# A change to a kernel

A Trainium2 kernel in Tile. Each change is traced through the code before it is run; then its result is given, and at the end why.

## The inputs

From the reference program:

~~~python
D_MODEL = 1024
BATCH = 1
SEQ = 512
DEPTH = 1
DEC_BATCH = 1
DEC_SEQ = 512
PAST_LEN = 128
MIX_W = D_MODEL
POOL_W = MIX_W // 2
POOL_WINDOWS = (2, 4, 8, 16)
N_POOL_GROUPS = len(POOL_WINDOWS)
POOL_GC = POOL_W // N_POOL_GROUPS
N_HEADS = 8
QK_NOPE = 64
QK_ROPE = 32
QK_DIM = QK_NOPE + QK_ROPE
V_DIM = 64
ATT_W = N_HEADS * V_DIM
Q_LORA = 384
KV_LORA = 256
ROPE_BASE = 10000.0
Q_BLOCK = 128
ATTN_SCALE = 1.0 / math.sqrt(QK_DIM)
IN_W = POOL_W + Q_LORA + KV_LORA + QK_ROPE
D_FF = int(math.ceil(D_MODEL * 8 / 3 / 256) * 256)
PLE_DIM = 256
EPS = 1e-6
kernel_name = "hybrid_pool_mla_encoder"
_drawn_inputs = setup_inputs
def setup_inputs(seed: int = 0) -> dict:
    key = jax.random.key(seed)
    ks = jax.random.split(key, 24)
    f = jnp.float32
    def nrm(k, shape, fan_in):
        return jax.random.normal(k, shape, f) * (fan_in ** -0.5)
    def gain(k, shape):
        return 1.0 + 0.1 * jax.random.normal(k, shape, f)
    L = DEPTH
    return {
        "x_prompt": jax.random.normal(ks[0], (BATCH, SEQ, D_MODEL), f),
        "x_sample": jax.random.normal(ks[1], (DEC_BATCH, DEC_SEQ, D_MODEL), f),
        "p_prompt": jax.random.normal(ks[2], (DEPTH, BATCH, SEQ, PLE_DIM), f),
        "p_sample": jax.random.normal(ks[3], (DEPTH, DEC_BATCH, DEC_SEQ, PLE_DIM), f),
        "ln1": gain(ks[4], (L, D_MODEL)),
        "w_in": nrm(ks[5], (L, D_MODEL, IN_W), D_MODEL),
        "w_pool": nrm(ks[6], (L, N_POOL_GROUPS, POOL_GC, POOL_GC), POOL_GC),
        "pool_scale": gain(ks[7], (L, POOL_W)),
        "q_a_norm": gain(ks[8], (L, Q_LORA)),
        "w_qb": nrm(ks[9], (L, Q_LORA, N_HEADS * QK_DIM), Q_LORA),
        "kv_a_norm": gain(ks[10], (L, KV_LORA)),
        "w_kvb": nrm(ks[11], (L, KV_LORA, N_HEADS * (QK_NOPE + V_DIM)), KV_LORA),
        "q_norm": gain(ks[12], (L, QK_DIM)),
        "k_norm": gain(ks[13], (L, QK_DIM)),
        "w_o": nrm(ks[14], (L, MIX_W, D_MODEL), MIX_W),
        "ln2": gain(ks[15], (L, D_MODEL)),
        "w_gate": nrm(ks[16], (L, D_MODEL, D_FF), D_MODEL),
        "w_up": nrm(ks[17], (L, D_MODEL, D_FF), D_MODEL),
        "w_down": nrm(ks[18], (L, D_FF, D_MODEL), D_FF),
        "ple_norm": gain(ks[19], (L, D_MODEL)),
        "w_ple_gate": nrm(ks[20], (L, D_MODEL, D_MODEL), D_MODEL),
        "w_ple_proj": nrm(ks[21], (L, PLE_DIM, D_MODEL), PLE_DIM),
    }
def setup_inputs(seed=0):
    import zlib
    import numpy as np
    out = dict(_drawn_inputs(seed))
    spreads = {}
    factors = {'q_a_norm': 8.0,
     'kv_a_norm': 6.068,
     'q_norm': 8.0,
     'k_norm': 8.0,
     'ple_norm': 19.616,
     'pool_scale': 3.946,
     'ln2': 2.917}
    for name, (base, spread) in spreads.items():
        noise = np.random.default_rng([zlib.crc32(name.encode()), seed]).standard_normal(out[name].shape)
        drawn = base * np.exp(spread * noise) if base else spread * noise
        out[name] = __import__('jax').numpy.asarray(drawn.astype(out[name].dtype))
    for name, factor in factors.items():
        out[name] = (out[name] * factor).astype(out[name].dtype)
    return out
~~~

## The kernel

This version passes the check below.

~~~python
import math
from contextlib import ExitStack
import numpy as np
import concourse.bass as bass
import concourse.bacc as bacc
import concourse.tile as tile
from concourse import mybir
from concourse.bass_utils import run_bass_kernel_spmd
from concourse._compat import with_exitstack
F32 = mybir.dt.float32
F32R = mybir.dt.float32r
AF = mybir.ActivationFunctionType
ALU = mybir.AluOpType
AX = mybir.AxisListType
P = 128
T = 512
NT = T // P
D = 1024
KD = D // P
NG = 4
WINDOWS = (2, 4, 8, 16)
PAD = 8
H = 8
NOPE = 64
ROPE = 32
HR = ROPE // 2
QK = NOPE + ROPE
VD = 64
QL = 384
KVL = 256
CKR = KVL + ROPE
FF = 2816
NF = FF // P
FC = 2
EPS = 1e-6
HG = 4
BUFS = {"A": 20, "QK": 8, "V": 4, "PT": 4, "W": 8, "R": 2, "F": 12, "G": 3}
C_ID = 0
C_COS = C_ID + P
C_SIN = C_COS + NT * HR
C_NSIN = C_SIN + NT * HR
C_EDGE = C_NSIN + NT * HR
C_END = C_EDGE + NG * 16
G_LN1, G_LN2, G_PLE, G_QA, G_KVA, G_PS, G_QN, G_KN, G_END = 0, 8, 16, 24, 27, 29, 33, 34, 35
@with_exitstack
def hybrid_layer(ctx: ExitStack, tc: tile.TileContext, a: dict, out: bass.AP):
    nc = tc.nc
    pool = ctx.enter_context(tc.tile_pool(name="sb", bufs=1))
    psum = ctx.enter_context(tc.tile_pool(name="ps", bufs=8, space=bass.MemoryType.PSUM))
    serial = [0]
    def nm(s):
        serial[0] += 1
        return f"{s}{serial[0]}"
    def sbuf(s, tag, shape, dt):
        return pool.tile([P] + shape, dt, tag=tag, name=nm(s), bufs=BUFS[tag])
    def At(s, tag="A", dt=F32R):
        return sbuf(s, tag, [2, T], dt)
    def Ft(s):
        return sbuf(s, "F", [T], F32)
    PSUM_BUFS = {"s": 3, "y": 1, "pt": 2, "g": 2}
    turn = [0, 0]
    LO = ["dve", "pool"]
    def Ps(s, tag=None):
        if tag is None:
            tag = ALL_BANKS[turn[0] * 3 % 8]
            turn[0] += 1
        return psum.tile([P, T], F32, tag=tag, name=nm(s), bufs=PSUM_BUFS[tag])
    def col(s, n=16, bufs=8):
        return pool.tile([P, n], F32, tag=f"c{n}", name=nm(s), bufs=bufs)
    def split(hi, lo, src, hi_eng="act", lo_eng="dve"):
        if hi_eng == "act":
            nc.scalar.activation(hi, src, AF.Copy)
        else:
            nc.vector.tensor_copy(hi, src)
        eng = nc.gpsimd if lo_eng == "pool" else nc.vector
        eng.tensor_tensor(lo, src, hi.bitcast(F32), op=ALU.subtract)
    def split_scaled(dst, src, g, rows=P):
        nc.scalar.activation(dst[:rows, 0, :], src, AF.Copy, scale=g)
        nc.vector.scalar_tensor_tensor(dst[:rows, 1, :], src, g, dst[:rows, 0, :].bitcast(F32),
                                       op0=ALU.mult, op1=ALU.subtract)
    def load(src, n=D, tag="R"):
        raw = sbuf("raw", tag, [D], F32)
        nc.sync.dma_start(raw[:, :n], src)
        return raw
    def weight(src, n=D, tag="W", hi="act", lo=None):
        raw = load(src, n)
        if lo is None:
            turn[1] += 1
            lo = LO[turn[1] % len(LO)]
        w = [sbuf("wh", tag, [D], F32R), sbuf("wl", tag, [D], F32R)]
        split(w[0][:, :n], w[1][:, :n], raw[:, :n], hi, lo)
        return w
    def mm3(ps, lhs, rhs, first, last):
        nc.tensor.matmul(ps, lhs[0], rhs[0], start=first, stop=False)
        nc.tensor.matmul(ps, lhs[0], rhs[1], start=False, stop=False)
        nc.tensor.matmul(ps, lhs[1], rhs[0], start=False, stop=last)
    def act(t, sl=slice(0, T), rows=P):
        return t[:rows, 0, sl], t[:rows, 1, sl]
    def cols(w, i, n=P):
        return w[0][:, i:i + n], w[1][:, i:i + n]
    def tok(t):
        return slice(t * P, (t + 1) * P)
    cst = pool.tile([P, C_END], F32, name="cst")
    gain = pool.tile([P, G_END], F32, name="gain")
    rg = pool.tile([P, 2, ROPE], F32, name="rg")
    ones = pool.tile([P, P], F32, name="ones")
    neghalf = pool.tile([P, 16], F32, name="neghalf")
    nc.sync.dma_start(gain, a["gains"])
    nc.vector.memset(ones, 1.0)
    nc.vector.memset(neghalf, -0.5)
    ident = cst[:, C_ID:C_ID + P]
    def gcol(c, rows=P):
        return gain[:rows, c:c + 1]
    def rsqrt(base, n, name):
        r = col(name)
        nc.gpsimd.tensor_tensor(r[:, :n], base, neghalf[:, :n], op=ALU.pow)
        return r
    def norm_columns(sq):
        ps = Ps("st", "g")
        for t in range(NT):
            nc.tensor.matmul(ps[:, t:t + 1], sq[:, tok(t)], ones[:, 0:1], start=True, stop=True)
        base = col("base")
        nc.vector.tensor_scalar(base[:, :NT], ps[:, :NT], 1.0 / D, EPS, op0=ALU.mult, op1=ALU.add)
        return rsqrt(base[:, :NT], NT, "r")
    def norm_rows(r):
        diag = Ft("diag")
        for t in range(NT):
            nc.vector.tensor_scalar(diag[:, tok(t)], ident, r[:, t:t + 1], None, op0=ALU.mult)
        ps = Ps("rb", "g")
        nc.tensor.matmul(ps, ones, diag, start=True, stop=True)
        return ps
    cos = cst[:, C_COS:C_COS + NT * HR].rearrange("p (t i) -> p t i", i=HR)
    sin = cst[:, C_SIN:C_SIN + NT * HR].rearrange("p (t i) -> p t i", i=HR)
    nsin = cst[:, C_NSIN:C_NSIN + NT * HR].rearrange("p (t i) -> p t i", i=HR)
    cc = pool.tile([P, 2, NT, ROPE], F32, name="cc")
    ss = pool.tile([P, 2, NT, ROPE], F32, name="ss")
    def tables():
        nc.sync.dma_start(cst, a["consts"])
        nc.sync.dma_start(rg.rearrange("p a b -> p (a b)"), a["rope_gains"].partition_broadcast(P))
        for j in range(2):
            g1 = rg[:, j:j + 1, 0:HR].broadcast_to([P, NT, HR])
            g2 = rg[:, j:j + 1, HR:ROPE].broadcast_to([P, NT, HR])
            nc.vector.tensor_tensor(cc[:, j, :, 0:HR], cos, g1, op=ALU.mult)
            nc.vector.tensor_tensor(cc[:, j, :, HR:ROPE], cos, g2, op=ALU.mult)
            nc.vector.tensor_tensor(ss[:, j, :, 0:HR], nsin, g2, op=ALU.mult)
            nc.vector.tensor_tensor(ss[:, j, :, HR:ROPE], sin, g1, op=ALU.mult)
    def square_sum(acc, x, first, eng):
        if first:
            nc.scalar.activation(acc, x, AF.Square)
        else:
            sq = Ft("sq")
            nc.scalar.activation(sq, x, AF.Square)
            eng.tensor_tensor(acc, acc, sq, op=ALU.add)
    class Seq:
        pass
    seqs = [Seq(), Seq()]
    s0, s1 = seqs
    for s, q in enumerate(seqs):
        q.s, q.heads, q.ys = s, {}, []
    ALL_BANKS = [tag for tag, n in PSUM_BUFS.items() for _ in range(n)]
    def gained(q, k, x):
        g = At("gx", "A" if q is s0 else "QK")
        split_scaled(g, x, gcol(G_LN1 + k))
        q.gx.append(g)
    def latents():
        w_cq = []
        for q in seqs:
            q.gx, q.x = [], []
        for k2 in range(KD // 2):
            if k2 == 1:
                tables()
            ws = a["w_cq"][:, k2 * 2 * QL:(k2 + 1) * 2 * QL]
            for q in seqs:
                x = sbuf("x", "V" if q is s0 else "PT", [2, T], F32)
                if k2 == 0 and q is s0:
                    nc.sync.dma_start(x[:, 0, :], a["xT"][q.s, :, 0, :])
                    w_cq.append(weight(ws, 2 * QL, lo="dve"))
                    nc.sync.dma_start(x[:, 1, :], a["xT"][q.s, :, 1, :])
                else:
                    nc.sync.dma_start(x, a["xT"][q.s, :, 2 * k2:2 * k2 + 2, :])
                for i in range(2):
                    gained(q, 2 * k2 + i, x[:, i, :])
                    q.x.append(x[:, i, :])
            if k2:
                w_cq.append(weight(ws, 2 * QL, lo="pool" if k2 == 3 else "dve"))
        def product(n, src, per, name, ws=None):
            acc = {(q, t): Ps(name, ALL_BANKS[q.s * NT + t]) for q in seqs for t in range(NT)}
            for k0 in range(0, KD, per):
                m = min(per, KD - k0)
                w = ws[k0 // per] if ws else weight(src[:, k0 * n:(k0 + m) * n], m * n)
                for q in seqs:
                    for k in range(k0, k0 + m):
                        for t in range(NT):
                            mm3(acc[q, t][:, :n], act(q.gx[k], tok(t)), cols(w, (k - k0) * n, n),
                                k == 0, k == KD - 1)
            res = {}
            for q in seqs:
                c = [sbuf(name, "A", [2, T], F32) for _ in range(NT // 2)]
                res[q] = [c[t // 2][:, t % 2, :] for t in range(NT)]
                for t in range(NT):
                    if t % 2:
                        nc.vector.tensor_copy(res[q][t][:, :n], acc[q, t][:, :n])
                    else:
                        nc.scalar.activation(res[q][t][:, :n], acc[q, t][:, :n], AF.Copy)
            return res
        cq = product(QL, a["w_cq"], 2, "cq", w_cq)
        for q in seqs:
            q.cq = cq[q]
            q.sq = Ft("sqx")
            for k in range(KD):
                square_sum(q.sq, q.x[k], k == 0, nc.gpsimd if k % 2 else nc.vector)
        for q in seqs:
            q.r1 = norm_columns(q.sq)
            ps = norm_rows(q.r1)
            q.rb = Ft("rb")
            nc.scalar.activation(q.rb, ps, AF.Copy)
        ck = product(CKR, a["w_ckv"], 3, "ck")
        for q in seqs:
            latent_norm(q, q.cq, QL)
        for q in seqs:
            q.ck = ck[q]
            latent_norm(q, q.ck, KVL)
            rope_key(q)
    def latent_norm(q, c, n):
        ssq = col("ssq")
        for t in range(NT):
            junk = Ft("junk")
            nc.scalar.activation(junk[:, :n], c[t][:, :n], AF.Square, accum_out=ssq[:, t:t + 1])
        base = col("base")
        nc.vector.tensor_tensor(base[:, :NT], ssq[:, :NT], q.r1[:, :NT], op=ALU.mult)
        nc.vector.tensor_tensor(base[:, :NT], base[:, :NT], q.r1[:, :NT], op=ALU.mult)
        nc.vector.tensor_scalar(base[:, :NT], base[:, :NT], 1.0 / n, EPS, op0=ALU.mult, op1=ALU.add)
        r = rsqrt(base[:, :NT], NT, "rl")
        nc.vector.tensor_tensor(r[:, :NT], r[:, :NT], q.r1[:, :NT], op=ALU.mult)
        for t in range(NT):
            nc.vector.tensor_scalar(c[t][:, :n], c[t][:, :n], r[:, t:t + 1], None, op0=ALU.mult)
    def rope_key(q):
        q.kr = pool.tile([P, NT, ROPE], F32, tag="kr", name=nm("kr"), bufs=2)
        q.krsq = col("krsq")
        for t in range(NT):
            kr = q.ck[t][:, KVL:CKR]
            nc.vector.tensor_scalar(kr, kr, q.r1[:, t:t + 1], None, op0=ALU.mult)
            junk = Ft("junk")
            nc.scalar.activation(junk[:, :ROPE], kr, AF.Square, accum_out=q.krsq[:, t:t + 1])
            tmp = Ft("krt")
            x1 = q.ck[t][:, KVL:KVL + HR]
            x2 = q.ck[t][:, KVL + HR:CKR]
            nc.vector.tensor_tensor(q.kr[:, t, :], kr, cc[:, 1, t, :], op=ALU.mult)
            nc.vector.tensor_tensor(tmp[:, 0:HR], x2, ss[:, 1, t, 0:HR], op=ALU.mult)
            nc.vector.tensor_tensor(tmp[:, HR:ROPE], x1, ss[:, 1, t, HR:ROPE], op=ALU.mult)
            nc.vector.tensor_tensor(q.kr[:, t, :], q.kr[:, t, :], tmp[:, :ROPE], op=ALU.add)
    def features(q):
        q.cqT, q.ckT = [], []
        for c, n, gc, res in ((q.cq, QL, G_QA, q.cqT), (q.ck, KVL, G_KVA, q.ckT)):
            for f in range(n // P):
                ps = Ps("lt", "g")
                for t in range(NT):
                    nc.tensor.transpose(ps[:, tok(t)], c[t][:, f * P:(f + 1) * P], ident)
                d = At("lat")
                split_scaled(d, ps, gcol(gc + f))
                res.append(d)
                yield
    def pooling():
        for q in seqs:
            q.yp = []
            q.ypt = [At("yp", dt=F32) for _ in range(NG // 2)]
        raw = load(a["w_pool"], NG * P)
        wp = (sbuf("wp", "F", [T], F32R), sbuf("wp", "F", [T], F32R))
        split(wp[0], wp[1], raw[:, :NG * P], lo_eng="pool")
        def mix(q, g, dev):
            ps = Ps("yp", "y")
            mm3(ps, cols(wp, g * P), dev, True, True)
            y = q.ypt[g // 2][:, g % 2, :]
            nc.scalar.activation(y, ps, AF.Copy, scale=gcol(G_PS + g))
            q.yp.append(y)
        before = None
        for g, w in enumerate(WINDOWS):
            wi = weight(a["w_pin"][g])
            for q in (s1, s0):
                ps = Ps("zp", "pt")
                for k in range(KD):
                    mm3(ps, cols(wi, k * P), act(q.gx[k]), k == 0, k == KD - 1)
                u = sbuf("u", "G", [T + 2 * PAD], F32)
                nc.vector.memset(u[:, 0:PAD], 0.0)
                nc.vector.memset(u[:, PAD + T:], 0.0)
                nc.vector.tensor_tensor(u[:, PAD:PAD + T], ps, q.rb, op=ALU.mult)
                win, lo, hi = sbuf("win", "G", [T + 2 * PAD], F32), 1, T + 2 * PAD
                nc.vector.tensor_tensor(win[:, lo:hi], u[:, lo - 1:hi - 1], u[:, lo:hi], op=ALU.add)
                half = 1
                while half * 2 < w:
                    d = sbuf("win", "G", [T + 2 * PAD], F32)
                    lo, hi = lo + half, hi - half
                    nc.vector.tensor_tensor(d[:, lo:hi], win[:, lo - half:hi - half], win[:, lo + half:hi + half],
                                            op=ALU.add)
                    half *= 2
                    win = d
                dev = Ft("dev")
                nc.vector.scalar_tensor_tensor(dev, win[:, PAD:PAD + T], 1.0 / w, u[:, PAD:PAD + T],
                                               op0=ALU.mult, op1=ALU.subtract)
                e = C_EDGE + g * 16
                for st, n, ec in ((0, w // 2, e), (T - w // 2 + 1, w // 2 - 1, e + 8)):
                    if n:
                        nc.vector.tensor_tensor(dev[:, st:st + n], win[:, PAD + st:PAD + st + n],
                                                cst[:, ec:ec + n], op=ALU.mult)
                        nc.vector.tensor_tensor(dev[:, st:st + n], dev[:, st:st + n],
                                                u[:, PAD + st:PAD + st + n], op=ALU.subtract)
                dT = (sbuf("devT", "F", [T], F32R), sbuf("devT", "F", [T], F32R))
                split(dT[0], dT[1], dev, lo_eng="pool")
                if before:
                    mix(*before)
                before = (q, g, dT)
                yield
        mix(*before)
        yield
    def project(q, hg, tag="A"):
        nq = HG * QK
        nw = HG * (NOPE + VD)
        eng = nc.vector if q is s0 and hg == 0 else nc.gpsimd
        wq = [weight(a["w_qb"][hg, :, 0:2 * nq], 2 * nq), weight(a["w_qb"][hg, :, 2 * nq:3 * nq], nq)]
        wq = [cols(wq[f // 2], f % 2 * nq, nq) for f in range(QL // P)]
        ssq = col("ssqq")
        qt = [At("q", tag, F32) for _ in range(NT // 2)]
        qt = [qt[t // 2][:, t % 2, :] for t in range(NT)]
        for t in range(NT):
            ps = Ps("q", "g")
            for f in range(QL // P):
                mm3(ps[:, :nq], act(q.cqT[f], tok(t)), wq[f], f == 0, f == QL // P - 1)
            nc.scalar.activation(qt[t][:, :nq], ps[:, :nq], AF.Copy)
            q3 = qt[t][:, :nq].rearrange("p (h d) -> p h d", d=QK)
            sq = Ft("sqq")
            sq3 = sq[:, :nq].rearrange("p (h d) -> p h d", d=QK)
            nc.scalar.activation(sq[:, :nq], qt[t][:, :nq], AF.Square)
            nc.vector.tensor_reduce(ssq[:, t * HG:(t + 1) * HG], sq3, axis=AX.X, op=ALU.add)
            x = q3[:, :, NOPE:QK]
            tmp = Ft("qt")
            m1 = tmp[:, 0:HG * ROPE].rearrange("p (h d) -> p h d", d=ROPE)
            m2 = tmp[:, HG * ROPE:2 * HG * ROPE].rearrange("p (h d) -> p h d", d=ROPE)
            eng.tensor_tensor(m1, x, cc[:, 0, t:t + 1, :].broadcast_to([P, HG, ROPE]), op=ALU.mult)
            eng.tensor_tensor(m2[:, :, 0:HR], x[:, :, HR:ROPE],
                                    ss[:, 0, t:t + 1, 0:HR].broadcast_to([P, HG, HR]), op=ALU.mult)
            eng.tensor_tensor(m2[:, :, HR:ROPE], x[:, :, 0:HR],
                                    ss[:, 0, t:t + 1, HR:ROPE].broadcast_to([P, HG, HR]), op=ALU.mult)
            eng.tensor_tensor(x, m1, m2, op=ALU.add)
            yield
        base = col("base")
        nc.vector.tensor_scalar(base, ssq, QK * EPS, None, op0=ALU.add)
        rq = rsqrt(base, NT * HG, "rq")
        wk = weight(a["w_kvb"][hg])
        ssk = col("ssk")
        kt = [At("k", tag, F32) for _ in range(NT // 2)]
        kt = [kt[t // 2][:, t % 2, :nq].rearrange("p (h d) -> p h d", d=QK) for t in range(NT)]
        v = [At("v", "V").rearrange("p a b -> p (a b)").rearrange("p (t h a d) -> p t h a d", t=NT, h=2, a=2)
             for _ in range(HG // 2)]
        for t in range(NT):
            ps = Ps("kv", "g")
            for f in range(KVL // P):
                mm3(ps, act(q.ckT[f], tok(t)), cols(wk, f * nw, nw), f == 0, f == KVL // P - 1)
            kv = ps.rearrange("p (h d) -> p h d", d=NOPE + VD)
            nc.scalar.activation(kt[t][:, :, 0:NOPE], kv[:, :, 0:NOPE], AF.Copy)
            for i in range(HG // 2):
                pv = kv[:, 2 * i:2 * i + 2, NOPE:]
                vt = v[i][:, t]
                split(vt[:, :, 0, :], vt[:, :, 1, :], pv)
            sq = Ft("sqk")
            sq3 = sq[:, :HG * NOPE].rearrange("p (h d) -> p h d", d=NOPE)
            nc.scalar.activation(sq3, kt[t][:, :, 0:NOPE], AF.Square)
            nc.vector.tensor_reduce(ssk[:, t * HG:(t + 1) * HG], sq3, axis=AX.X, op=ALU.add)
            yield
        rk = col("rk")
        for t0 in range(0, NT, 2):
            base = col("base")
            for t in range(t0, t0 + 2):
                nc.vector.tensor_scalar(base[:, t * HG:(t + 1) * HG], ssk[:, t * HG:(t + 1) * HG], q.krsq[:, t:t + 1],
                                        1.0 / QK, op0=ALU.add, op1=ALU.mult)
            both = slice(t0 * HG, (t0 + 2) * HG)
            nc.vector.tensor_scalar(base[:, both], base[:, both], EPS, None, op0=ALU.add)
            nc.gpsimd.tensor_tensor(rk[:, both], base[:, both], neghalf[:, both], op=ALU.pow)
            for t in range(t0, t0 + 2):
                rb = rk[:, t * HG:(t + 1) * HG].rearrange("p (h o) -> p h o", o=1)
                nc.gpsimd.tensor_tensor(kt[t][:, :, 0:NOPE], kt[t][:, :, 0:NOPE], rb.broadcast_to([P, HG, NOPE]),
                                        op=ALU.mult)
                nc.gpsimd.tensor_tensor(kt[t][:, :, NOPE:QK], q.kr[:, t:t + 1, :].broadcast_to([P, HG, ROPE]),
                                        rb.broadcast_to([P, HG, ROPE]), op=ALU.mult)
        yield
        for h in range(HG):
            both = []
            for src, g in ((qt, G_QN), (kt, G_KN)):
                ps = Ps("qkt", "s" if q is s0 and hg == 0 else "g")
                for t in range(NT):
                    x = src[t][:, h * QK:(h + 1) * QK] if src is qt else src[t][:, h, :]
                    nc.tensor.transpose(ps[:QK, tok(t)], x, ident)
                d = At("qkT", "QK")
                split_scaled(d, ps[:QK, :], gcol(g, QK), rows=QK)
                both.append(d)
            q.heads[hg * HG + h] = (both[0], both[1], rq, v[h // 2], h)
            yield
    def scores(q, h, t):
        qT, kT, rq, _, hh = q.heads[h]
        ps = Ps("s", "s")
        mm3(ps, act(qT, tok(t), QK), act(kT, rows=QK), True, True)
        r = rq[:, t * HG + hh:t * HG + hh + 1]
        c = col("sm", 4, 12)
        nc.vector.tensor_reduce(c[:, 0:1], ps, axis=AX.X, op=ALU.max, negate=True)
        nc.vector.tensor_tensor(c[:, 1:2], c[:, 0:1], r, op=ALU.mult)
        p = Ft("p")
        nc.scalar.activation(p, ps, AF.Exp, scale=r, bias=c[:, 1:2], accum_out=c[:, 2:3])
        nc.vector.reciprocal(c[:, 3:4], c[:, 2:3])
        nc.gpsimd.tensor_scalar(p, p, c[:, 3:4], 1.0, op0=ALU.mult, op1=ALU.mult)
        q.p[h].append(p)
    def turned(q, h, j):
        ps = Ps("pt", "pt")
        for t in range(NT):
            nc.tensor.transpose(ps[:, tok(t)], q.p[h][t][:, j * P:(j + 1) * P], ident)
        pt = At("pt", "PT")
        split(pt[:, 0, :], pt[:, 1, :], ps)
        q.pt[h].append(pt)
    def values(q, h, j):
        _, _, _, v, hh = q.heads[h]
        if j == 0:
            q.y[h] = Ps("y", "y")
        vv = v[:, j, hh % 2].rearrange("p a d -> p (a d)")
        for i in range(2):
            nc.tensor.matmul(q.y[h], vv, q.pt[h][j][:, i, :], start=(j == 0 and i == 0), stop=(j == NT - 1 and i == 1))
    def head_out(q, h):
        if h % 4 == 0:
            q.ya4 = At("ya", dt=F32)
        y = q.ya4[:, h // 2 % 2, :]
        if h % 2 == 0:
            q.ya.append(y)
        o = h % 2 * VD
        f = Ft("yf")
        nc.scalar.activation(f[:VD, :], q.y[h][VD:, :], AF.Copy)
        nc.vector.tensor_tensor(y[o:o + VD, :], q.y[h][:VD, :], f[:VD, :], op=ALU.add)
    def attention(must, more, after):
        for q in seqs:
            q.p = {h: [] for h in range(H)}
            q.pt = {h: [] for h in range(H)}
            q.y, q.ya = {}, []
        heads = [(q, h) for q in seqs for h in range(H)]
        for t in range(NT):
            scores(s0, 0, t)
        for n, (q, h) in enumerate(heads):
            block = must[n // HG]
            for i in range(NT):
                if h % HG == HG - 1 and i == 0:
                    run(block)
                if n + 1 < len(heads):
                    scores(*heads[n + 1], i)
                turned(q, h, i)
                if i:
                    values(q, h, i - 1)
                for _ in range(RATE[n // HG]):
                    if next(block, 0) is not None and n >= 2 * HG:
                        next(more, None)
            values(q, h, NT - 1)
            head_out(q, h)
            after(q, h)
    def mixed(q, i):
        y = At("ys")
        src = (q.yp + q.ya)[i]
        split(y[:, 0, :], y[:, 1, :], src, lo_eng="pool" if i % 2 else "dve")
        q.ys.append(y)
    def output(q, htag, bank):
        while len(q.ys) < KD:
            mixed(q, len(q.ys))
            if len(q.ys) % 4 == 0:
                yield
        q.h = []
        q.sq = Ft("sqh")
        for m in range(KD):
            w = weight(a["w_o"][m])
            if m % 2 == 0:
                hp = At("h", htag, F32)
                nc.sync.dma_start(hp, a["xT"][q.s, :, m:m + 2, :])
            ps = Ps("o", bank)
            for k in range(KD):
                mm3(ps, cols(w, k * P), act(q.ys[k]), k == 0, k == KD - 1)
                if k == KD // 2 - 1:
                    yield
            hm = hp[:, m % 2, :]
            nc.vector.tensor_tensor(hm, hm, ps, op=ALU.add)
            q.h.append(hm)
            square_sum(q.sq, hm, m == 0, nc.gpsimd if m % 2 else nc.vector)
            yield
    def normed(q, gc):
        rb = norm_rows(norm_columns(q.sq))
        q.u = []
        for k in range(KD):
            t = Ft("un")
            nc.vector.scalar_tensor_tensor(t, q.h[k], gcol(gc + k), rb, op0=ALU.mult, op1=ALU.mult)
            u = At("u")
            split(u[:, 0, :], u[:, 1, :], t, lo_eng="pool" if k % 2 else "dve")
            q.u.append(u)
    def run(*gens):
        for g in gens:
            for _ in g:
                pass
    def both(g, other, n=1000):
        for _ in g:
            if n:
                next(other, None)
                n -= 1
            yield
        if n > 100:
            yield from other
    def chain(*gens):
        for g in gens:
            yield from g
    s0, s1 = seqs
    def steps(g, n):
        for _ in range(n):
            next(g, None)
    RATE = (1, 2, 1, 1)
    latents()
    pools = pooling()
    steps(pools, 1)
    run(both(features(s0), pools, 2))
    run(both(project(s0, 0, "PT"), pools))
    LO = ["pool"]
    o0 = output(s0, "A", "g")
    def early(q, h):
        if q is s1 and h >= 5 and h % 2:
            while len(s1.ys) < len(s1.yp + s1.ya):
                mixed(s1, len(s1.ys))
    attention([project(s0, 1), chain(features(s1), project(s1, 0)), project(s1, 1), iter(())], o0, early)
    run(o0)
    last = output(s1, "V", None)
    steps(last, 8)
    normed(s0, G_LN2)
    run(last)
    normed(s1, G_LN2)
    LO = ["pool"]
    def gate_up(f):
        wg = weight(a["w_gate"][f])
        wu = weight(a["w_up"][f])
        for q in seqs:
            pg = Ps("g")
            for k in range(KD):
                mm3(pg, cols(wg, k * P), act(q.u[k]), k == 0, k == KD - 1)
            sil = Ft("sil")
            nc.scalar.activation(sil, pg, AF.Silu)
            pu = Ps("up")
            for k in range(KD):
                mm3(pu, cols(wu, k * P), act(q.u[k]), k == 0, k == KD - 1)
            nc.vector.tensor_tensor(sil, sil, pu, op=ALU.mult)
            hh = At("hh", "QK")
            split(hh[:, 0, :], hh[:, 1, :], sil)
            q.hh.append(hh)
    def down(c, wd):
        final = c == NF // FC - 1
        for q in seqs:
            if final:
                q.sq = Ft("sqp")
            for m in range(KD):
                ps = Ps("d")
                for i in range(FC):
                    mm3(ps, cols(wd[i], m * P), act(q.hh[c * FC + i]), i == 0, i == FC - 1)
                nc.vector.tensor_tensor(q.h[m], q.h[m], ps, op=ALU.add)
                if final:
                    square_sum(q.sq, q.h[m], m == 0, nc.vector)
    for q in seqs:
        q.hh = []
    for c in range(NF // FC):
        for i in range(FC):
            gate_up(c * FC + i)
            if c and i == 0:
                wd = [weight(a["w_down"][(c - 1) * FC + j], tag="PT") for j in range(FC)]
        if c:
            down(c - 1, wd)
    down(NF // FC - 1, [weight(a["w_down"][NF - FC + j], tag="PT") for j in range(FC)])
    wpp = [weight(a["w_pp"][f]) for f in range(2)]
    for q in seqs:
        raw = load(a["pT"][q.s])
        q.pT = []
        for f in range(2):
            d = At("pT", "PT")
            split(d[:, 0, :], d[:, 1, :], raw[:, f * T:(f + 1) * T])
            q.pT.append(d)
    normed(s0, G_PLE)
    emb = []
    for m in range(KD):
        e = At("emb", "QK", F32)
        for q in seqs:
            ps = Ps("e")
            for f in range(2):
                mm3(ps, cols(wpp[f], m * P), act(q.pT[f]), f == 0, f == 1)
            nc.scalar.activation(e[:, q.s, :], ps, AF.Copy)
        emb.append(e)
    normed(s1, G_PLE)
    for m in range(KD):
        w = weight(a["w_pg"][m])
        for q in seqs:
            ps = Ps("pg")
            for k in range(KD):
                mm3(ps, cols(w, k * P), act(q.u[k]), k == 0, k == KD - 1)
            sg = Ft("sg")
            nc.scalar.activation(sg, ps, AF.Sigmoid)
            nc.vector.tensor_tensor(sg, sg, emb[m][:, q.s, :], op=ALU.mult)
            nc.vector.tensor_tensor(sg, sg, q.h[m], op=ALU.add)
            nc.sync.dma_start(out[q.s, :, m, :], sg)
def _shape_constants():
    c = np.zeros((P, C_END), np.float32)
    c[:, C_ID:C_ID + P] = np.eye(P, dtype=np.float32)
    inv = np.float32(10000.0) ** (-np.arange(0, ROPE, 2, dtype=np.float32) / np.float32(ROPE))
    ang = np.arange(T, dtype=np.float32)[:, None] * inv.astype(np.float32)[None, :]
    for c0, tab in ((C_COS, np.cos(ang)), (C_SIN, np.sin(ang)), (C_NSIN, -np.sin(ang))):
        c[:, c0:c0 + NT * HR] = tab.astype(np.float32).reshape(NT, P, HR).transpose(1, 0, 2).reshape(P, NT * HR)
    t = np.arange(T)
    for g, w in enumerate(WINDOWS):
        cnt = np.clip(t - w // 2 + w, 0, T) - np.clip(t - w // 2, 0, T)
        rec = (1.0 / cnt).astype(np.float32)
        e = C_EDGE + g * 16
        c[:, e:e + w // 2] = rec[:w // 2]
        n = w // 2 - 1
        if n:
            c[:, e + 8:e + 8 + n] = rec[T - n:]
    return c
def kernel(**inputs):
    i = {k: np.asarray(v) for k, v in inputs.items()}
    def features(x):
        t, d = x.shape
        return x.T.reshape(d // P, P, t).transpose(1, 0, 2)
    def col_tiles(w):
        k, m = w.shape
        return w.reshape(k // P, P, m // P, P).transpose(2, 1, 0, 3).reshape(m // P, P, k)
    def row_tiles(w):
        return w.reshape(w.shape[0] // P, P, w.shape[1])
    def k_tiles(w):
        return w.reshape(w.shape[0] // P, P, w.shape[1]).transpose(1, 0, 2).reshape(P, -1)
    def head_groups(w):
        k, m = w.shape
        n = H // HG
        return w.reshape(k // P, P, n, m // n).transpose(2, 1, 0, 3).reshape(n, P, -1)
    def columns(v):
        return v.reshape(-1, P).T
    w_in = i["w_in"][0]
    gains = np.ones((P, G_END), np.float32)
    for c0, name in ((G_LN1, "ln1"), (G_LN2, "ln2"), (G_PLE, "ple_norm"), (G_QA, "q_a_norm"), (G_KVA, "kv_a_norm"),
                     (G_PS, "pool_scale")):
        v = columns(i[name][0])
        gains[:, c0:c0 + v.shape[1]] = v
    gains[:NOPE, G_QN] = i["q_norm"][0, :NOPE]
    gains[:NOPE, G_KN] = i["k_norm"][0, :NOPE]
    arrays = {
        "xT": np.stack([features(i["x_prompt"][0]), features(i["x_sample"][0])]),
        "pT": np.stack([features(i["p_prompt"][0, 0]), features(i["p_sample"][0, 0])]),
        "w_cq": k_tiles(w_in[:, T:T + QL]),
        "w_ckv": k_tiles(w_in[:, T + QL:]),
        "w_pin": col_tiles(w_in[:, :T]),
        "w_pool": i["w_pool"][0].transpose(1, 0, 2).reshape(P, NG * P),
        "w_qb": head_groups(i["w_qb"][0]),
        "w_kvb": head_groups(i["w_kvb"][0]),
        "w_o": col_tiles(i["w_o"][0]),
        "w_gate": col_tiles(i["w_gate"][0]),
        "w_up": col_tiles(i["w_up"][0]),
        "w_down": row_tiles(i["w_down"][0]),
        "w_pg": col_tiles(i["w_ple_gate"][0]),
        "w_pp": row_tiles(i["w_ple_proj"][0]),
        "gains": gains,
        "rope_gains": np.concatenate([i["q_norm"][0, NOPE:], i["k_norm"][0, NOPE:]]),
        "consts": _shape_constants(),
    }
    nc = bacc.Bacc("TRN2", target_bir_lowering=False, num_devices=1, dynamic_dma_scratch_size=1024)
    maps, aps = {}, {}
    for name, v in arrays.items():
        v = np.ascontiguousarray(v)
        maps[f"in_{name}"] = v
        aps[name] = nc.dram_tensor(f"in_{name}", v.shape, mybir.dt.from_np(v.dtype), kind="ExternalInput").ap()
    out = nc.dram_tensor("out_y", (2, P, KD, T), F32, kind="ExternalOutput").ap()
    with tile.TileContext(nc, schedule_with_timeline_sim=True) as tc:
        hybrid_layer(tc, aps, out)
    r = run_bass_kernel_spmd(nc, [maps], core_ids=[0])
    y = r.results[0]["out_y"]
    ys = [np.ascontiguousarray(y[s].transpose(2, 1, 0).reshape(1, T, D)) for s in range(2)]
    return ys[0], ys[1]
~~~

## The check

Each version is built for the chip and then run in the instruction-level simulator with its race detector on. The run must end, and the outputs must be finite and agree with the reference within bounds. A version can fail by a data race, a semaphore race, a deadlock, NaN or inf, wrong values, a read of memory that it has not written, or a refusal by the build. The simulator fills memory that was never written with NaN and refuses most reads of bytes that still belong to an earlier tile. Tile gives a tile its slot at its first write; tiles of one tag take their slots in the order in which the code first writes them, while other ready work may be reordered; a deadlock over slots is found when the kernel is built.

## Change 1, to the kernel above

~~~diff
--- before.py
+++ after.py
@@ -34,7 +34,7 @@
 FC = 2
 EPS = 1e-6
 HG = 4
-BUFS = {"A": 20, "QK": 8, "V": 4, "PT": 4, "W": 8, "R": 2, "F": 12, "G": 3}
+BUFS = {"A": 20, "QK": 8, "V": 4, "PT": 4, "W": 6, "R": 2, "L": 3, "F": 11}
 C_ID = 0
 C_COS = C_ID + P
 C_SIN = C_COS + NT * HR
@@ -65,6 +65,8 @@
             tag = ALL_BANKS[turn[0] * 3 % 8]
             turn[0] += 1
         return psum.tile([P, T], F32, tag=tag, name=nm(s), bufs=PSUM_BUFS[tag])
+    def long_tile(s):
+        return sbuf(s, "L", [NT, QL], F32)
     def col(s, n=16, bufs=8):
         return pool.tile([P, n], F32, tag=f"c{n}", name=nm(s), bufs=bufs)
     def split(hi, lo, src, hi_eng="act", lo_eng="dve"):
@@ -193,19 +195,18 @@
                         for t in range(NT):
                             mm3(acc[q, t][:, :n], act(q.gx[k], tok(t)), cols(w, (k - k0) * n, n),
                                 k == 0, k == KD - 1)
-            res = {}
-            for q in seqs:
-                c = [sbuf(name, "A", [2, T], F32) for _ in range(NT // 2)]
-                res[q] = [c[t // 2][:, t % 2, :] for t in range(NT)]
-                for t in range(NT):
-                    if t % 2:
-                        nc.vector.tensor_copy(res[q][t][:, :n], acc[q, t][:, :n])
-                    else:
-                        nc.scalar.activation(res[q][t][:, :n], acc[q, t][:, :n], AF.Copy)
-            return res
+            return acc
+        def taken(acc):
+            for t, (dst, src) in enumerate(acc):
+                if t % 2:
+                    nc.vector.tensor_copy(dst, src)
+                else:
+                    nc.scalar.activation(dst, src, AF.Copy)
         cq = product(QL, a["w_cq"], 2, "cq", w_cq)
         for q in seqs:
-            q.cq = cq[q]
+            q.cq = long_tile("cq")
+            taken([(q.cq[:, t, :], cq[q, t][:, :QL]) for t in range(NT)])
+        for q in seqs:
             q.sq = Ft("sqx")
             for k in range(KD):
                 square_sum(q.sq, q.x[k], k == 0, nc.gpsimd if k % 2 else nc.vector)
@@ -218,14 +219,19 @@
         for q in seqs:
             latent_norm(q, q.cq, QL)
         for q in seqs:
-            q.ck = ck[q]
+            q.ck = sbuf("ck", "A", [NT, KVL], F32)
+            q.kr = pool.tile([P, NT, ROPE], F32, tag="kr", name=nm("kr"), bufs=2)
+            for t in range(NT):
+                both = [(q.ck[:, t, :], ck[q, t][:, :KVL]), (q.kr[:, t, :], ck[q, t][:, KVL:CKR])]
+                taken(both if t % 2 else both[::-1])
+        for q in seqs:
             latent_norm(q, q.ck, KVL)
             rope_key(q)
     def latent_norm(q, c, n):
         ssq = col("ssq")
         for t in range(NT):
             junk = Ft("junk")
-            nc.scalar.activation(junk[:, :n], c[t][:, :n], AF.Square, accum_out=ssq[:, t:t + 1])
+            nc.scalar.activation(junk[:, :n], c[:, t, :], AF.Square, accum_out=ssq[:, t:t + 1])
         base = col("base")
         nc.vector.tensor_tensor(base[:, :NT], ssq[:, :NT], q.r1[:, :NT], op=ALU.mult)
         nc.vector.tensor_tensor(base[:, :NT], base[:, :NT], q.r1[:, :NT], op=ALU.mult)
@@ -233,29 +239,26 @@
         r = rsqrt(base[:, :NT], NT, "rl")
         nc.vector.tensor_tensor(r[:, :NT], r[:, :NT], q.r1[:, :NT], op=ALU.mult)
         for t in range(NT):
-            nc.vector.tensor_scalar(c[t][:, :n], c[t][:, :n], r[:, t:t + 1], None, op0=ALU.mult)
+            nc.vector.tensor_scalar(c[:, t, :], c[:, t, :], r[:, t:t + 1], None, op0=ALU.mult)
     def rope_key(q):
-        q.kr = pool.tile([P, NT, ROPE], F32, tag="kr", name=nm("kr"), bufs=2)
         q.krsq = col("krsq")
         for t in range(NT):
-            kr = q.ck[t][:, KVL:CKR]
+            kr = q.kr[:, t, :]
             nc.vector.tensor_scalar(kr, kr, q.r1[:, t:t + 1], None, op0=ALU.mult)
             junk = Ft("junk")
             nc.scalar.activation(junk[:, :ROPE], kr, AF.Square, accum_out=q.krsq[:, t:t + 1])
             tmp = Ft("krt")
-            x1 = q.ck[t][:, KVL:KVL + HR]
-            x2 = q.ck[t][:, KVL + HR:CKR]
-            nc.vector.tensor_tensor(q.kr[:, t, :], kr, cc[:, 1, t, :], op=ALU.mult)
-            nc.vector.tensor_tensor(tmp[:, 0:HR], x2, ss[:, 1, t, 0:HR], op=ALU.mult)
-            nc.vector.tensor_tensor(tmp[:, HR:ROPE], x1, ss[:, 1, t, HR:ROPE], op=ALU.mult)
-            nc.vector.tensor_tensor(q.kr[:, t, :], q.kr[:, t, :], tmp[:, :ROPE], op=ALU.add)
+            nc.vector.tensor_tensor(tmp[:, 0:HR], kr[:, HR:ROPE], ss[:, 1, t, 0:HR], op=ALU.mult)
+            nc.vector.tensor_tensor(tmp[:, HR:ROPE], kr[:, 0:HR], ss[:, 1, t, HR:ROPE], op=ALU.mult)
+            nc.vector.tensor_tensor(kr, kr, cc[:, 1, t, :], op=ALU.mult)
+            nc.vector.tensor_tensor(kr, kr, tmp[:, :ROPE], op=ALU.add)
     def features(q):
         q.cqT, q.ckT = [], []
         for c, n, gc, res in ((q.cq, QL, G_QA, q.cqT), (q.ck, KVL, G_KVA, q.ckT)):
             for f in range(n // P):
                 ps = Ps("lt", "g")
                 for t in range(NT):
-                    nc.tensor.transpose(ps[:, tok(t)], c[t][:, f * P:(f + 1) * P], ident)
+                    nc.tensor.transpose(ps[:, tok(t)], c[:, t, f * P:(f + 1) * P], ident)
                 d = At("lat")
                 split_scaled(d, ps, gcol(gc + f))
                 res.append(d)
@@ -273,6 +276,8 @@
             y = q.ypt[g // 2][:, g % 2, :]
             nc.scalar.activation(y, ps, AF.Copy, scale=gcol(G_PS + g))
             q.yp.append(y)
+        def padded(s):
+            return sbuf(s, "PT", [T + 2 * PAD], F32)
         before = None
         for g, w in enumerate(WINDOWS):
             wi = weight(a["w_pin"][g])
@@ -280,15 +285,15 @@
                 ps = Ps("zp", "pt")
                 for k in range(KD):
                     mm3(ps, cols(wi, k * P), act(q.gx[k]), k == 0, k == KD - 1)
-                u = sbuf("u", "G", [T + 2 * PAD], F32)
+                u = padded("u")
                 nc.vector.memset(u[:, 0:PAD], 0.0)
                 nc.vector.memset(u[:, PAD + T:], 0.0)
                 nc.vector.tensor_tensor(u[:, PAD:PAD + T], ps, q.rb, op=ALU.mult)
-                win, lo, hi = sbuf("win", "G", [T + 2 * PAD], F32), 1, T + 2 * PAD
+                win, lo, hi = padded("win"), 1, T + 2 * PAD
                 nc.vector.tensor_tensor(win[:, lo:hi], u[:, lo - 1:hi - 1], u[:, lo:hi], op=ALU.add)
                 half = 1
                 while half * 2 < w:
-                    d = sbuf("win", "G", [T + 2 * PAD], F32)
+                    d = padded("win")
                     lo, hi = lo + half, hi - half
                     nc.vector.tensor_tensor(d[:, lo:hi], win[:, lo - half:hi - half], win[:, lo + half:hi + half],
                                             op=ALU.add)
@@ -312,24 +317,23 @@
                 yield
         mix(*before)
         yield
-    def project(q, hg, tag="A"):
+    def project(q, hg):
         nq = HG * QK
         nw = HG * (NOPE + VD)
         eng = nc.vector if q is s0 and hg == 0 else nc.gpsimd
         wq = [weight(a["w_qb"][hg, :, 0:2 * nq], 2 * nq), weight(a["w_qb"][hg, :, 2 * nq:3 * nq], nq)]
         wq = [cols(wq[f // 2], f % 2 * nq, nq) for f in range(QL // P)]
         ssq = col("ssqq")
-        qt = [At("q", tag, F32) for _ in range(NT // 2)]
-        qt = [qt[t // 2][:, t % 2, :] for t in range(NT)]
+        qt = long_tile("q")
         for t in range(NT):
             ps = Ps("q", "g")
             for f in range(QL // P):
                 mm3(ps[:, :nq], act(q.cqT[f], tok(t)), wq[f], f == 0, f == QL // P - 1)
-            nc.scalar.activation(qt[t][:, :nq], ps[:, :nq], AF.Copy)
-            q3 = qt[t][:, :nq].rearrange("p (h d) -> p h d", d=QK)
+            nc.scalar.activation(qt[:, t, :], ps[:, :nq], AF.Copy)
+            q3 = qt[:, t, :].rearrange("p (h d) -> p h d", d=QK)
             sq = Ft("sqq")
             sq3 = sq[:, :nq].rearrange("p (h d) -> p h d", d=QK)
-            nc.scalar.activation(sq[:, :nq], qt[t][:, :nq], AF.Square)
+            nc.scalar.activation(sq[:, :nq], qt[:, t, :], AF.Square)
             nc.vector.tensor_reduce(ssq[:, t * HG:(t + 1) * HG], sq3, axis=AX.X, op=ALU.add)
             x = q3[:, :, NOPE:QK]
             tmp = Ft("qt")
@@ -347,8 +351,8 @@
         rq = rsqrt(base, NT * HG, "rq")
         wk = weight(a["w_kvb"][hg])
         ssk = col("ssk")
-        kt = [At("k", tag, F32) for _ in range(NT // 2)]
-        kt = [kt[t // 2][:, t % 2, :nq].rearrange("p (h d) -> p h d", d=QK) for t in range(NT)]
+        kl = long_tile("k")
+        kt = [kl[:, t, :].rearrange("p (h d) -> p h d", d=QK) for t in range(NT)]
         v = [At("v", "V").rearrange("p a b -> p (a b)").rearrange("p (t h a d) -> p t h a d", t=NT, h=2, a=2)
              for _ in range(HG // 2)]
         for t in range(NT):
@@ -384,11 +388,10 @@
         yield
         for h in range(HG):
             both = []
-            for src, g in ((qt, G_QN), (kt, G_KN)):
+            for src, g in ((qt, G_QN), (kl, G_KN)):
                 ps = Ps("qkt", "s" if q is s0 and hg == 0 else "g")
                 for t in range(NT):
-                    x = src[t][:, h * QK:(h + 1) * QK] if src is qt else src[t][:, h, :]
-                    nc.tensor.transpose(ps[:QK, tok(t)], x, ident)
+                    nc.tensor.transpose(ps[:QK, tok(t)], src[:, t, h * QK:(h + 1) * QK], ident)
                 d = At("qkT", "QK")
                 split_scaled(d, ps[:QK, :], gcol(g, QK), rows=QK)
                 both.append(d)
@@ -440,47 +443,51 @@
         for t in range(NT):
             scores(s0, 0, t)
         for n, (q, h) in enumerate(heads):
-            block = must[n // HG]
+            b = n // HG
             for i in range(NT):
                 if h % HG == HG - 1 and i == 0:
-                    run(block)
+                    run(must[b])
                 if n + 1 < len(heads):
                     scores(*heads[n + 1], i)
                 turned(q, h, i)
                 if i:
                     values(q, h, i - 1)
-                for _ in range(RATE[n // HG]):
-                    if next(block, 0) is not None and n >= 2 * HG:
-                        next(more, None)
+                for _ in range(RATE[b]):
+                    next(must[b], None)
+                if i in MORE[b]:
+                    next(more[b], None)
             values(q, h, NT - 1)
             head_out(q, h)
             after(q, h)
-    def mixed(q, i):
+            if h % HG == HG - 1:
+                run(more[b])
+    def mixed(q, i, lo="pool"):
         y = At("ys")
         src = (q.yp + q.ya)[i]
-        split(y[:, 0, :], y[:, 1, :], src, lo_eng="pool" if i % 2 else "dve")
+        split(y[:, 0, :], y[:, 1, :], src, lo_eng=lo)
         q.ys.append(y)
-    def output(q, htag, bank):
-        while len(q.ys) < KD:
+    def output(q, half, htag, bank):
+        n = KD // 2
+        while len(q.ys) < n * (half + 1):
             mixed(q, len(q.ys))
-            if len(q.ys) % 4 == 0:
-                yield
-        q.h = []
-        q.sq = Ft("sqh")
+        yield
+        if not half:
+            q.h = []
         for m in range(KD):
-            w = weight(a["w_o"][m])
             if m % 2 == 0:
-                hp = At("h", htag, F32)
-                nc.sync.dma_start(hp, a["xT"][q.s, :, m:m + 2, :])
+                w = weight(a["w_o"][half, m // 2])
+                if not half:
+                    hp = At("h", htag, F32)
+                    nc.sync.dma_start(hp, a["xT"][q.s, :, m:m + 2, :])
+                    q.h += [hp[:, 0, :], hp[:, 1, :]]
             ps = Ps("o", bank)
-            for k in range(KD):
-                mm3(ps, cols(w, k * P), act(q.ys[k]), k == 0, k == KD - 1)
-                if k == KD // 2 - 1:
-                    yield
-            hm = hp[:, m % 2, :]
-            nc.vector.tensor_tensor(hm, hm, ps, op=ALU.add)
-            q.h.append(hm)
-            square_sum(q.sq, hm, m == 0, nc.gpsimd if m % 2 else nc.vector)
+            for k in range(n):
+                mm3(ps, cols(w, (m % 2 * n + k) * P), act(q.ys[n * half + k]), k == 0, k == n - 1)
+            nc.vector.tensor_tensor(q.h[m], q.h[m], ps, op=ALU.add)
+            if half:
+                if m == 0:
+                    q.sq = Ft("sqh")
+                square_sum(q.sq, q.h[m], m == 0, nc.gpsimd if m % 2 else nc.vector)
             yield
     def normed(q, gc):
         rb = norm_rows(norm_columns(q.sq))
@@ -511,21 +518,21 @@
         for _ in range(n):
             next(g, None)
     RATE = (1, 2, 1, 1)
+    MORE = ((1, 3), (1, 3), (), (1, 3))
     latents()
     pools = pooling()
     steps(pools, 1)
     run(both(features(s0), pools, 2))
-    run(both(project(s0, 0, "PT"), pools))
+    run(both(project(s0, 0), pools))
     LO = ["pool"]
-    o0 = output(s0, "A", "g")
     def early(q, h):
-        if q is s1 and h >= 5 and h % 2:
-            while len(s1.ys) < len(s1.yp + s1.ya):
-                mixed(s1, len(s1.ys))
-    attention([project(s0, 1), chain(features(s1), project(s1, 0)), project(s1, 1), iter(())], o0, early)
-    run(o0)
-    last = output(s1, "V", None)
-    steps(last, 8)
+        if h >= 5 and h % 2:
+            while len(q.ys) < len(q.yp + q.ya):
+                mixed(q, len(q.ys))
+    attention([project(s0, 1), chain(features(s1), project(s1, 0)), project(s1, 1), iter(())],
+              [output(s0, 0, "A", "g"), output(s1, 0, "A", "g"), iter(()), output(s0, 1, None, "g")], early)
+    last = output(s1, 1, None, None)
+    steps(last, 3)
     normed(s0, G_LN2)
     run(last)
     normed(s1, G_LN2)
@@ -623,6 +630,9 @@
     def col_tiles(w):
         k, m = w.shape
         return w.reshape(k // P, P, m // P, P).transpose(2, 1, 0, 3).reshape(m // P, P, k)
+    def quarter_tiles(w):
+        k, m = w.shape
+        return w.reshape(2, k // P // 2, P, m // P // 2, 2, P).transpose(0, 3, 2, 4, 1, 5).reshape(2, m // P // 2, P, -1)
     def row_tiles(w):
         return w.reshape(w.shape[0] // P, P, w.shape[1])
     def k_tiles(w):
@@ -650,7 +660,7 @@
         "w_pool": i["w_pool"][0].transpose(1, 0, 2).reshape(P, NG * P),
         "w_qb": head_groups(i["w_qb"][0]),
         "w_kvb": head_groups(i["w_kvb"][0]),
-        "w_o": col_tiles(i["w_o"][0]),
+        "w_o": quarter_tiles(i["w_o"][0]),
         "w_gate": col_tiles(i["w_gate"][0]),
         "w_up": col_tiles(i["w_up"][0]),
         "w_down": row_tiles(i["w_down"][0]),
~~~

### Trace

1. The diff, hunk by hunk.
 - `BUFS`: W 8 to 6, F 12 to 11, G removed, L added with 3 slots.
 - `long_tile`: an L tile of [4, 384] fp32, 6144 bytes.
 - `product` returns PSUM accumulators; `taken` evacuates them into an L tile for cq, and into an A tile plus `q.kr` for ck.
 - `latent_norm`, `rope_key` and `features` index 3-D tiles; RoPE for k becomes in place on `q.kr`.
 - `pooling`: u and win move from G to PT.
 - `project`: q and k move from A or PT to L.
 - `attention`: per-block `more` lists, `MORE`, and a drain of `more[b]` at the block's end.
 - `mixed`/`output`: two halves of K, with h accumulated in two passes. h for both sequences is asked for under tag A.
 - `early` now serves both sequences; `last` takes 3 steps before `normed(s0)`.
 - Host: `quarter_tiles` for `w_o`.

2. Space in bytes per partition. A 81920, QK 32768, V 16384, PT 16384, W 24576, R 8192, L 18432, F 22528, together 221184. The rest: cst 1536, gain 140, rg 256, ones 512, neghalf 64, cc and ss 2048, c16 512, c4 192, kr 1024, together 6284. The total is 227468, and about 227680 with 32-byte padding. The partition has 229376 bytes, and 1024 for `dynamic_dma_scratch_size` leaves 228352. It fits, narrowly.

3. Host layout. `quarter_tiles` reshapes k to (half, 4, P) and m to (4, 2, P), then orders (half, m pair, P, parity, k, P). The column for parity e and k is (e*4+k)*128, and the kernel reads `(m % 2 * n + k) * P` with n = 4. They agree, and each row is 1024 long, which is `load`'s default.

4. Does the in-place RoPE read overwritten values? `tmp[:, 0:HR]` reads `kr[:, HR:ROPE]` and `tmp[:, HR:ROPE]` reads `kr[:, 0:HR]` before `kr` is multiplied by `cc`. The square sum also precedes it in code, and Tile tracks these accesses. The values hold.

5. PSUM during evacuation of ck. For each t, `taken` has two engines read one accumulator: ScalarE takes its first item and VectorE its second, both in one bank. The Trainium skill's PSUM page says that two engines' reads on one bank and quadrant collide. The Tile layer serializes any same-bank pair of engines within a tensor, so this closes.

6. Tag L with 3 slots. Order of first writes: cq s0, cq s1, q and k of (s0,0), q and k of (s0,1), then those of s1. k(s0,0) needs cq s0, which `features(s0)` has finished with. q(s0,1) and k(s0,1) reuse the (s0,0) slots, whose transposes come earlier. cq s1 stays until `features(s1)` in block 1, and q(s1,0) follows it. Never more than 3 are live.

7. Tags PT and F. The pooling chain needs u, win and d, so 3 of 4 PT slots. F in block 3 holds 8 p tiles, `sqh` and one `sq`: 10 of 11. During pooling it holds rb 2, wp 2, the previous devT 2, dev and devT 2: 9, plus project's temporaries sqq and qt, which are not live at those lines. Both fit.

8. Tag A before attention: gx s0 8, ck 2, lat 5, ypt 4, at most 19 of 20. Block 0: ck s1 1, lat 5, ypt s1 2, ys 4, h s0 4, ya 1, which is 17.

9. Tag A in block 1. At the end of h=6: h s0 4, ya 1, lat s1 5, ys s1 4, h s1 3, ys s0 3, which is 20. At h=7, i=3, m=6 asks for the fourth h s1 tile, the 21st. Does that stop? The matmuls of m=6 and m=7 do not read `hp`; they fill the two "g" banks, since no other "g" tile is written between them. m=7's matmuls are the last readers of ys s1, so four slots come free and `hp` gets one. Ready work may be reordered, so this tight place resolves.

10. Block 3: h 8, ys s0 4, ya s1 up to 2, ys s1 3, which is 17. Then `steps(last, 3)` and `normed(s0, G_LN2)`: h 8, ys s1 4 and u s0 8 make exactly 20. It still fits.

11. `run(last)` frees ys s1, leaving h s0 4, h s1 4 and u s0 8, so 16. `normed(s1, G_LN2)` runs `u = At("u")` eight times, with the default tag A. Demand is 24 against 20 slots. The removed call `output(s1, "V", None)` had put h of s1 in V, giving 4+8+8 = 20; the new call is `output(s1, 0, "A", "g")`.

12. Can anything release four slots before u[4] of s1 is written? h of both sequences is read in `down` and again in the closing `nc.vector.tensor_tensor(sg, sg, q.h[m], op=ALU.add)`, so it lives to the end. u of s0 is last read by `gate_up(21)`. Could s0 run ahead through all 22 values of f? Each `gate_up(f)` writes `hh` for s0 and then s1 under tag QK, in code order. `hh` of (f=0, s1) needs pg of s1, which accumulates over k = 0 to 7 and so reads u[4] to u[7] of s1. Those wait for slots, so `hh` of (f=1, s0) cannot be written either, and u of s0 is never released. The cycle is closed, whatever the reordering.

13. Forecast: values and space hold as far as traced, and the squeeze at step 9 resolves. The A tag, asked for 24 concurrently live tiles in 20 slots, cannot be satisfied on any schedule, and a slot deadlock is found when the kernel is built, before any run. A deadlock is expected first.

Verdict before the run: it deadlocks (chance of passing: 3 in 100).

### Result

The version deadlocked.

~~~text
DeadlockException: Deadlock detected!
Tile wh1009_4646 (needed by I-4648, InstActivation from kernel.py::74) is waiting for a slot of tag 'W' of pool 'sb' (bufs=6); all of that tag's slots are held by wh1006_4640, wh992_4516, wh995_4522, wl1007_4641, wl993_4517, wl996_4523.
Tile raw1022_4768 (needed by I-4769, InstDMACopy from kernel.py::85) is waiting for a slot of tag 'R' of pool 'sb' (bufs=2); all of that tag's slots are held by raw1008_4644, raw1019_4762.
Tile u984_4496 (needed by I-4497, InstActivation from kernel.py::74) is waiting for a slot of tag 'A' of pool 'sb' (bufs=20); all of that tag's slots are held by h355_1790, h401_1989, h444_2180, h476_2320, h535_2567, h595_2836, h634_3001, h662_3125, u934_4300, u936_4305, u938_4310, u940_4315, u942_4320, u944_4325, u946_4330, u948_4335, u976_4476, u978_4481, u980_4486, u982_4491.
If the tiles on a line above must be live at the same time, raise bufs= for their tag or give some of them another tag.
  line 680, in kernel: with tile.TileContext(nc, schedule_with_timeline_sim=True) as tc:
~~~

## Trying a fix

Steps 11 and 12 found it. u984_4496 is u[4] of s1, and the 20 A holders are eight h, the eight u of s0 (u934 to u948) and s1's first four (u976 to u982). wh1009_4646 and raw1022_4768 are prefetched weights behind that stall. Four tiles need another tag.

~~~diff
--- before.py
+++ after.py
@@ -496,5 +496,5 @@
             t = Ft("un")
             nc.vector.scalar_tensor_tensor(t, q.h[k], gcol(gc + k), rb, op0=ALU.mult, op1=ALU.mult)
-            u = At("u")
+            u = At("u", "V" if q is s1 and k < KD // 2 else "A")
             split(u[:, 0, :], u[:, 1, :], t, lo_eng="pool" if k % 2 else "dve")
             q.u.append(u)
~~~

Tag A then holds 8 h, 8 u of s0 and 4 u of s1, exactly 20. V carries four u of s1, after its last reader in attention, and again at G_PLE once the gate_up reads end. Shapes match, so space stays 227680 bytes at most. W with 6 slots covers wg, wu and one prefetched weight; wd stays in PT. The remaining risk is a race or wrong value in the new evacuation or half sums, never yet run. Chance of passing: 88 in 100.

The patched version passed the check.

The build now gets past the deadlock, and the simulator run agrees with the reference, so the half sums and the new evacuation hold too; the patched version was not run on a chip. The patch cures the fault and keeps the change whole. It gives up four V slots, idle after attention, and leaves A with no spare slot. Four `u` of s0 could have gone to V instead; no run tested that.

## Why change 1 failed

The rule, from the statement of the check and the message, is that a tile needs a free slot of its tag at its first write. Before the change `output(s1, "V", None)` kept the four `h` tiles of s1 in V, so A needed 4 + 8 + 8 = 20. The call `output(s1, 0, "A", "g")` took that away. That call runs in block 1, while V still holds `v`, and all four V slots are free only after attention.

On a chip. The build stops while the instructions are being ordered, so no program exists and nothing reaches a chip.

The trace in hindsight. The forecast was right, and steps 11 and 12 decided it. Step 12 closed the cycle through `hh` in tag QK; the message shows the stall in W and R as well, since the second weight of f=1 gets no slot. Both lead to the same block.

The tight place of step 9 is settled: all eight `h` tiles are among the holders, so `hp` of m=6 got its slot. The narrow space sum of step 2 and the 20 of step 10 are settled by the patched version, which keeps those tags and sizes.

To carry over. When a change moves a long-lived tile from one tag to another, recount the tiles of the receiving tag at every later phase, and ask whether the work that would free a slot itself needs the tile that is waiting.
